# A change to a kernel

A Trainium2 kernel in raw Bass. Each change is traced through the code before it is run; then its result is given, and at the end why.

## The inputs

From the reference program:

~~~python
D_MODEL = 1024
BATCH = 1
SEQ = 256
DEPTH = 1
HEAD_DIM = 64
N_HEADS_MIX = 8
BRANCH_WIDTH = N_HEADS_MIX * HEAD_DIM
N_BRANCHES = 3
IDX_HEADS = 16
IDX_DIM = 64
TOPK_MAX = 256
Q_BLOCK = 128
D_FF = 4 * D_MODEL
LN_EPS = 1e-5
DEEPNORM_ALPHA = (2.0 * DEPTH) ** 0.25
DEEPNORM_BETA = (8.0 * DEPTH) ** -0.25
FORGET_BIAS_MEAN = 3.0
IN_SIZES = (
    BRANCH_WIDTH, BRANCH_WIDTH, BRANCH_WIDTH,
    IDX_HEADS * IDX_DIM, IDX_DIM, IDX_HEADS,
    BRANCH_WIDTH, BRANCH_WIDTH, BRANCH_WIDTH,
    N_HEADS_MIX,
    BRANCH_WIDTH, BRANCH_WIDTH, BRANCH_WIDTH,
    N_BRANCHES * D_MODEL,
)
V_SECTIONS = (2, 8, 12)
IN_COLS = sum(IN_SIZES)
CHUNK = 64
EPS = 1e-6
HG_HEADS = 8
HG_DK = 128
HG_DV = D_MODEL // HG_HEADS
HG_WIDTH_K = HG_HEADS * HG_DK
HG_WIDTH_V = HG_HEADS * HG_DV
GDN_QK_HEADS = 8
GDN_V_HEADS = 16
GDN_DK = 128
GDN_DV = 128
GDN_WIDTH_K = GDN_QK_HEADS * GDN_DK
GDN_WIDTH_V = GDN_V_HEADS * GDN_DV
CONV_K = 4
D_FF_2 = 2816
IN_WIDTH = sum(IN_SIZES_2)
def setup_inputs(seed=0):
    out = dict(first_inputs(seed))
    for name, value in second_inputs(seed + 1).items():
        if name != "x":
            out[name + "_2"] = value
    return out
def setup_inputs(seed=0):
    import zlib
    import numpy as np
    out = dict(_drawn_inputs(seed))
    spreads = {}
    factors = {'b_forget': 59.528,
     'hgrn_lb_logits_2': 3.314,
     'hgrn_out_norm_2': 4.25,
     'gdn_out_norm_2': 3.673,
     'ffn2_norm_2': 3.152}
    for name, (base, spread) in spreads.items():
        noise = np.random.default_rng([zlib.crc32(name.encode()), seed]).standard_normal(out[name].shape)
        drawn = base * np.exp(spread * noise) if base else spread * noise
        out[name] = __import__('jax').numpy.asarray(drawn.astype(out[name].dtype))
    for name, factor in factors.items():
        out[name] = (out[name] * factor).astype(out[name].dtype)
    return out
~~~

## The kernel

This version passes the check below. Parts that the changes do not touch are left out, as marked.

~~~python
from contextlib import ExitStack
import concourse.bass as bass
from concourse import mybir
ALU = mybir.AluOpType
ACT = mybir.ActivationFunctionType
AX_X = mybir.AxisListType.X
F32 = mybir.dt.float32
F32R = mybir.dt.float32r
I32 = mybir.dt.int32
ds = bass.ds
P = 128
T = 256
TT = T // P
D = 1024
KT = D // P
HD = 64
NH = 8
BW = NH * HD
# ... lines 19 to 33 left out
SIZES = (BW, BW, BW, IDXH * HD, HD, IDXH, BW, BW, BW, NH, BW, BW, BW, 3 * D)
# ... lines 35 to 38 left out
VH = 2 * GH
# ... lines 40 to 44 left out
LEVELS = 7
# ... lines 46 to 64 left out
def emit(nc, ctx, a, out):
    def sb(name, shape, dt=F32):
        return ctx.enter_context(nc.sbuf_tensor(name, shape, dt))
    def sem(name):
        return ctx.enter_context(nc.semaphore(name))
# ... lines 70 to 77 left out
    ident = sb("ident", [P, P])
# ... lines 79 to 81 left out
    lmask = sb("lmask", [P, 7, P])
    lmask_t = sb("lmask_t", [P, 7, P])
# ... lines 84 to 87 left out
    class Carver:
        def __init__(self):
            self.at = 0
        def __call__(self, n):
            self.at += n
            assert self.at <= ARENA, self.at
            return arena[:, self.at - n:self.at]
    def grid(ap, **sizes):
        names = " ".join(sizes)
        return ap.rearrange(f"p ({names}) -> p {names}", **sizes)
# ... lines 98 to 131 left out
    spare.at = ARENA - 2560
# ... lines 133 to 135 left out
    late.at = 24 * T + 64
# ... lines 137 to 145 left out
    keep.at = ARENA - 320
# ... lines 147 to 153 left out
    late_end = late.at
    mix = Carver()
    gates2 = grid(mix(16 * T), n=GH, b=2, t=T)
    o_h = grid(mix(GH * T), n=GH, t=T)
    hq, hk, hf, hb = (mix(T) for _ in range(4))
    dd = grid(mix(2 * T), b=2, t=T)
    kqd = grid(mix(2 * T), b=2, t=T)
    eh, hr = dd[:, 0, :], kqd[:, 0, :]
    sct = mix(3 * P)
    hv = grid(mix(T), i=TT, c=P)
    hsg = mix(T)
    hsq, hrs = mix(T), mix(T)
    hvt = hsq
    gbc = grid(mix(4 * P), i=TT, e=2, c=P)
    raw = grid(mix(4 * (T + 4)), n=4, t=T + 4)
    acc = grid(mix(4 * T), n=4, t=T)
    eg = raw.rearrange("p n t -> p (n t)")[:, 0:4 * T]
    cwt = grid(mix(4 * CONV), j=CONV, n=4)
    beta, nbeta = (grid(mix(TT * VH), i=TT, h=VH) for _ in range(2))
    gdec, gam = (grid(mix(TT * VH), i=TT, h=VH) for _ in range(2))
    gmx = mix(VH)
    abx = grid(mix(TT * 2 * VH), i=TT, h=2 * VH)
    ab_t = hrs
    abn = grid(mix(TT * VH), i=TT, h=VH)
    bst, nbst, gst = (grid(mix(4), i=TT, e=2) for _ in range(3))
    gmst = mix(2)
    vsd = grid(mix(4 * P), i=TT, e=2, c=P)
    lt = grid(mix(6 * P), e=2, k=3 * P)
    nt = grid(mix(4 * P), i=TT, e=2, c=P)
    mt = grid(mix(2 * P), e=2, c=P)
# ... lines 184 to 189 stand in the diff
    assert mix.at <= ARENA - 320 and late_end <= ARENA - 320, (mix.at, late_end)
    fin_row = rows[:, 0, :]
    gain1, gain_mix, gain2 = mrg, mrg2, mrg
    G = ctx.enter_context(nc.psum_tensor("G", [P, 2, 512], F32))
    M = ctx.enter_context(nc.psum_tensor("M", [P, 6, 512], F32))
    def ffbank(r):
        return G[:, r, :] if r < 2 else M[:, 5, :]
    def halved(ap, l, side):
        return ap.rearrange("p (n h s) -> p n h s", h=2, s=1 << l)[:, :, side, :]
    def packed(ap, l):
        return ap.rearrange("p (n s) -> p n s", s=1 << l)
    def halved4(x, l, side):
# ... lines 202 to 207 stand in the diff
    par_loaded = sem("par_loaded")
    rows_loaded = sem("rows_loaded")
    gains_loaded = sem("gains_loaded")
    y_first, y_half = sem("y_first"), sem("y_half")
    summed0, half_summed, summed1 = sem("summed0"), sem("half_summed"), sem("summed1")
    normed0, half_normed, normed1 = sem("normed0"), sem("half_normed"), sem("normed1")
    ln_centred, ln_scaled = sem("ln_centred"), sem("ln_scaled")
    ln_rstd = [sem(f"ln_rstd{i}") for i in range(TT)]
    rms_rstd = [sem(f"rms_rstd{i}") for i in range(TT)]
    w_loaded = [sem(f"w_loaded{s}") for s in range(RING)]
    slot_passed = sem("slot_passed")
    waited = sem("waited")
    hi_ready = sem("hi_ready")
# ... lines 221 to 227 left out
        sem(n) for n in ("fg_ready", "fln_ready", "logf_ready", "cum_done", "c_ready"))
# ... lines 229 to 232 left out
        sem(n) for n in ("z_done", "sp_ready", "lom_ready", "later_done", "lb_ready", "ex_ready", "stick_ready"))
# ... lines 234 to 243 left out
        sem(n) for n in ("branch_used", "mrg_ready", "mh_ready", "ml_ready"))
    var_ready = sem("var_ready")
    ffr_ready, hh_ready, h_ready = (sem(n) for n in ("ffr_ready", "hh_ready", "h_ready"))
    stored = sem("stored")
    yh_used = sem("yh_used")
    vecs_loaded, vec_done, vec_ready = (sem(n) for n in ("vecs_loaded", "vec_done", "vec_ready"))
    ab_ready, abln_ready, g_ready, gsum_done, lb_exp = (
        sem(n) for n in ("ab_ready", "abln_ready", "g_ready", "gsum_done", "lb_exp"))
    hpv_done, hsq_ready, hss_done, hrs_ready, hfin, eh_ready, qk_ready = (
        sem(n) for n in ("hpv_done", "hsq_ready", "hss_done", "hrs_ready", "hfin", "eh_ready", "qk_ready"))
    f_ready, lnf_ready, dd_ready, lev_exp, wl_ready, lev_done, sc_used, hvt_done, hv_ready = (
        sem(n) for n in ("f_ready", "lnf_ready", "dd_ready", "lev_exp", "wl_ready", "lev_done", "sc_used", "hvt_done",
                         "hv_ready"))
    conv_ready, act_ready, sq_ready, ss_done, rs_ready, vt_done, v_ready, gbc_ready, gam_done, lt_pre, lt_ready = (
        sem(n) for n in ("conv_ready", "act_ready", "sq_ready", "ss_done", "rs_ready", "vt_done", "v_ready",
# ... lines 259 to 266 stand in the diff
        sem(n) for n in ("gsq_ready", "gss_done", "grs_ready", "og_ready", "ogh_ready", "ogl_ready"))
    gate_tanh, gate2_tanh = sem("gate_tanh"), sem("gate2_tanh")
    ohh_ready, ohl_ready, ym_ready, ymh_ready, yml_ready = (
        sem(n) for n in ("ohh_ready", "ohl_ready", "ym_ready", "ymh_ready", "yml_ready"))
    block = ctx.enter_context(nc.Block())
    w_in = a["w_in"][0].rearrange("(k p) c -> p k c", p=P)
    w_br = a["w_branch"][0].rearrange("i (k p) c -> i p k c", p=P)
    w_out = a["w_out"][0].rearrange("(k p) c -> p k c", p=P)
    w_f1 = a["w_ff1"][0].rearrange("(k p) c -> p k c", p=P)
    w_f2 = a["w_ff2"][0].rearrange("(k p) c -> p k c", p=P)
    w_up1, w_down1, w_in2, w_bh, w_bg, w_out2, w_up2, w_down2 = (
        a[name][0].rearrange("(k p) c -> p k c", p=P) for name in (
            "ffn1_w_in_2", "ffn1_w_out_2", "w_in_2", "w_branch_hgrn_2", "w_branch_gdn_2", "w_out_2",
# ... lines 280 to 287 left out
    def _(sp):
        def slot_free(c):
# ... lines 290 to 292 left out
            sp.sem_inc(slot_passed, 1)
# ... lines 294 to 310 left out
        for lo_, col, n in ((0, O_KI, HD), (HD, O_KI, HD + IDXH), (P + IDXH, O_FG, NH)):
# ... lines 312 to 412 left out
    def _(pool):
        b = [0]
        def done(ins):
            b[0] += 1
            ins.then_inc(built, 1)
        def settle():
            pool.wait_ge(built, b[0])
        def blocks02(ap):
            return ap.rearrange("p (b c) -> p b c", b=3)[:, 0:3:2, :]
        done(nc.gpsimd.memset(ident[:], 0.0))
        done(nc.gpsimd.memset(ones[:], 1.0))
        settle()
        done(nc.gpsimd.affine_select(out=ident[:], in_=ident[:], pattern=[[-1, P]], compare_op=ALU.not_equal,
                                     fill=1.0, base=0, channel_multiplier=1))
        done(nc.gpsimd.memset(tri[:], 1.0))
        done(nc.gpsimd.memset(below[:], 1.0))
        done(nc.gpsimd.memset(caus, 0.0))
        done(nc.gpsimd.memset(strict, 1.0))
        done(nc.gpsimd.memset(eps[:, 0:1], LN_EPS))
        done(nc.gpsimd.memset(eps[:, 1:2], RMS_EPS))
        for h in range(NH):
            done(nc.gpsimd.memset(slopes[:, h:h + 1], -(2.0 ** (-8.0 * (h + 1) / NH))))
        done(nc.gpsimd.memset(lmask[:], 0.0))
        done(nc.gpsimd.memset(lmask_t[:], 0.0))
        settle()
        done(nc.gpsimd.affine_select(out=tri[:], in_=tri[:], pattern=[[1, P]], compare_op=ALU.is_ge,
                                     fill=0.0, base=0, channel_multiplier=-1))
        done(nc.gpsimd.affine_select(out=below[:], in_=below[:], pattern=[[-1, P]], compare_op=ALU.is_gt,
                                     fill=0.0, base=0, channel_multiplier=1))
        done(nc.gpsimd.affine_select(out=blocks02(caus), in_=blocks02(caus), pattern=[[0, 2], [-1, P]],
                                     compare_op=ALU.is_ge, fill=NEG, base=0, channel_multiplier=1))
        done(nc.gpsimd.affine_select(out=blocks02(strict), in_=blocks02(strict), pattern=[[0, 2], [1, P]],
                                     compare_op=ALU.is_gt, fill=0.0, base=0, channel_multiplier=-1))
        done(nc.gpsimd.iota(dist[:, 0:P], pattern=[[-1, P]], base=0, channel_multiplier=1,
                            allow_small_or_imprecise_dtypes=True))
        done(nc.gpsimd.iota(dist[:, P:3 * P], pattern=[[-1, T]], base=P, channel_multiplier=1,
                            allow_small_or_imprecise_dtypes=True))
        def level(l):
            sz = 1 << l
            nb = P // (2 * sz)
            right = lmask[:, l, :].rearrange("p (n h s) -> p n h s", h=2, s=sz)[:, :, 1, :]
            left = lmask_t[:, l, :].rearrange("p (n h s) -> p n h s", h=2, s=sz)[:, :, 0, :]
            for view, base in ((right, 0), (left, -sz)):
                done(nc.gpsimd.memset(view, 1.0))
                settle()
                done(nc.gpsimd.affine_select(out=view, in_=view, pattern=[[-2 * sz, nb], [0, sz]],
                                             compare_op=ALU.is_ge, fill=0.0, base=base, channel_multiplier=1))
                settle()
                done(nc.gpsimd.affine_select(out=view, in_=view, pattern=[[2 * sz, nb], [0, sz]],
                                             compare_op=ALU.is_ge, fill=0.0, base=sz - 1 - base, channel_multiplier=-1))
        for l in range(LEVELS):
# ... lines 464 to 471 left out
    def _(act):
        def settle():
            nc.scalar.drain()
        def split(base, i=0, step=0):
# ... lines 476 to 481 left out
            if isinstance(c, int) and c == 0:
                nc.scalar.activation(small_cols(w_hi), small_cols(w_raw), ACT.Copy).then_inc(hi_ready, 1)
            else:
                nc.scalar.activation(w_hi[:, slot, :], w_raw[:, slot, :], ACT.Copy).then_inc(hi_ready, 1)
        def x_hi(n):
            for i in range(TT):
                for h in range(2):
                    act.wait_ge(xt_done, 4 * n + 2 * i + h + 1)
                    nc.scalar.activation(xa_hi[:, 4 * h:4 * h + 4, P * i:P * i + P], x_half(i, h), ACT.Copy).then_inc(xh_ready, 1)
# ... lines 491 to 509 left out
        def gate_copy(c, bank, tile):
            act.wait_ge(gemm_done, c + 1)
            nc.scalar.activation(gates[:, ds(tile, 2), :].rearrange("p n t -> p (n t)"), G[:, bank, :],
                                 ACT.Copy).then_inc(evac[bank], 1)
# ... lines 514 to 527 left out
        def pt_copy(n, bank, dst, p):
            act.wait_ge(pt_done[n], p + 1)
            nc.scalar.activation(dst, M[:, bank:bank + 2, 0:3 * P], ACT.Copy).then_inc(pt_ready[n], 1)
        def o_hi(n, bank, p):
            act.wait_ge(o_done[n], p + 1)
            nc.scalar.activation(xb_hi[:, ds(4 * n + p, 1), :].rearrange("p k t -> p (k t)"),
                                 M[:, bank, 0:T], ACT.Copy).then_inc(oh_ready[n], 1)
# ... lines 535 to 559 left out
        with act.Fori(0, 2) as half:
            for i in range(3):
                own = gates[:, ds(8 * i + half * 4, 4), :].rearrange("p n t -> p (n t)")
                nc.scalar.activation(own, own, ACT.Tanh, scale=0.5).then_inc(gate_tanh, 1)
                split(c0 + i + RING, half, 3)
            act.wait_ge(mrg_ready, half + 1)
            nc.scalar.activation(xa_hi[:, ds(half * 4, 4), :].rearrange("p k t -> p (k t)"), mrg,
                                 ACT.Copy, scale=0.5).then_inc(mh_ready, 1)
# ... lines 568 to 576 left out
        def ln_scale(n):
            act.wait_ge(ln_centred, n)
            settle()
            nc.scalar.activation(tmp[:, 0, :], tmp[:, 0, :], ACT.Copy, scale=stat[:, 34:35]).then_inc(ln_scaled, 1)
# ... lines 581 to 590 left out
        def ff_hi(r, turn):
            act.wait_ge(evac[r], EV_FF[r] + turn + 1)
            nc.scalar.activation(xb_hi[:, 2 * r:2 * r + 2, :].rearrange("p k t -> p (k t)"), ffs[:, r, :],
                                 ACT.Copy).then_inc(hh_ready, 1)
# ... lines 595 to 632 left out
        def ffn(c0, ev):
            def hidden(c, i, step, n, turn, tile):
# ... lines 635 to 637 left out
                nc.scalar.activation(xb_hi[:, tile, :], ffn_h[:, n, :], ACT.Copy).then_inc(hh_ready, 1)
# ... lines 639 to 683 left out
        def head(i, gemm, main):
# ... lines 685 to 691 left out
            def level_exp(l):
                if not main:
                    return
                act.wait_ge(dd_ready, l + (i - 1) * 8)
                buf = dd[:, l % 2, :]
                if l == 8:
                    nc.scalar.activation(buf[:, 0:P], buf[:, 0:P], ACT.Exp, scale=-1.0)
                    nc.scalar.activation(buf[:, P:T], hb[:, P:T], ACT.Exp).then_inc(lev_exp, 1)
                    return
                half = buf.rearrange("p (n h s) -> p n h s", h=2, s=1 << (l - 1))
                nc.scalar.activation(half[:, :, 0, :], half[:, :, 0, :], ACT.Exp, scale=-1.0)
                nc.scalar.activation(half[:, :, 1, :], half[:, :, 1, :], ACT.Exp).then_inc(lev_exp, 1)
            def z_copy(l):
# ... lines 705 to 712 stand in the diff
                act.wait_ge(hfin, k1)
                nc.scalar.activation(xa_hi[:, k0:k1, :], o_h[:, k0:k1, :], ACT.Copy).then_inc(ohh_ready, 1)
# ... lines 715 to 725 stand in the diff
            level_exp(3)
            y_copy(1)
            z_copy(2)
            split_j(0)
            level_exp(4)
            y_copy(2)
            z_copy(3)
            level_exp(5)
            y_copy(3)
            z_copy(4)
# ... lines 736 to 741 stand in the diff
            z_copy(6)
            level_exp(8)
            if main:
                act.wait_ge(wl_ready, i * 8)
            if gemm:
                chunk_done(2)
                nc.scalar.activation(eh, G[:, 1, T:2 * T], ACT.Exp, scale=-1.0).then_inc(eh_ready, 1)
                act.wait_ge(conv_ready, i + 1)
                nc.scalar.activation(acc, acc, ACT.Silu).then_inc(act_ready, 1)
                nc.scalar.activation(hq, G[:, 1, 0:T], ACT.Silu).then_inc(evac[1], 1)
            if main:
                act.wait_ge(evac[1], EV_HEADS[1] + 3 + (i - 1) * 3)
                nc.scalar.activation(hsg, hsg, ACT.Silu)
                act.wait_ge(evac[0], EV_HEADS[0] + 3 + (i - 1) * 3)
                nc.scalar.activation(sgz, sgz, ACT.Silu).then_inc(gate_ready, 1)
                own = gates2[:, ds(i - 1, 1), :, :].rearrange("p n b t -> p (n b t)")
                nc.scalar.activation(own, own, ACT.Tanh, scale=0.5).then_inc(gate2_tanh, 1)
# ... lines 759 to 762 left out
            if main:
# ... lines 764 to 771 left out
            if main:
# ... lines 773 to 781 left out
            if main:
                act.wait_ge(go_done, i)
                nc.scalar.activation(zi, M[:, 5, :].rearrange("p (i e c) -> p i e c", i=TT, e=2), ACT.Square).then_inc(gsq_ready, 1)
            split_j(3)
            if gemm:
                chunk_done(3)
                nc.scalar.activation(gates2[:, ds(i, 1), :, :].rearrange("p n b t -> p (n b t)"), G[:, 0, :], ACT.Copy
                                     ).then_inc(evac[0], 1)
            if gemm:
                act.wait_ge(vt_done, i + 1)
                nc.scalar.activation(vsd, M[:, 2, :].rearrange("p (i e c) -> p i e c", i=TT, e=2), ACT.Copy).then_inc(v_ready, 1)
                act.wait_ge(lt_pre, i + 1)
                nc.scalar.activation(lt, lt, ACT.Exp).then_inc(lt_ready, 1)
            if not gemm:
                split(FIRST["yh"] + RING)
            if main:
                act.wait_ge(gss_done, i)
                nc.scalar.activation(xi, M[:, 4, :].rearrange("p (i e c) -> p i e c", i=TT, e=2), ACT.Ln, scale=1.0 / P,
                                     bias=eps[:, 1:2])
                settle()
                nc.scalar.activation(xi, xi, ACT.Exp, scale=-0.5).then_inc(grs_ready, 1)
            if not gemm:
                split(FIRST["yh"] + 1 + RING)
            if main:
                act.wait_ge(og_ready, i)
                nc.scalar.activation(xb_hi[:, ds(i * 2 - 2, 2), :].rearrange("p k t -> p (k t)"),
                                     zi.rearrange("p i e c -> p (i e c)"), ACT.Copy).then_inc(ogh_ready, 1)
# ... lines 809 to 815 stand in the diff
                nc.scalar.activation(hv.rearrange("p i c -> p (i c)"), M[:, 1, 0:T], ACT.Copy).then_inc(hv_ready, 1)
        head(0, True, False)
        with act.Fori(1, GH) as i:
            head(i, True, True)
        head(GH, False, True)
        for c in range(FIRST["yh"] + 2, FIRST["wout2"] - 4):
            split(c + RING)
        for u in range(4):
            act.wait_ge(ym_ready, 2 * u + 2)
            nc.scalar.activation(xa_hi[:, 2 * u:2 * u + 2, :], o_h[:, 2 * u:2 * u + 2, :], ACT.Copy).then_inc(ymh_ready, 1)
            split(FIRST["wout2"] - 4 + u + RING)
        c0 = FIRST["wout2"]
# ... lines 828 to 840 left out
    def _(dve):
        v = nc.vector
        def settle():
            v.drain()
# ... lines 845 to 880 left out
        v.tensor_tensor(fgx, wi[:, :, IDXH:SMALL], bfor.unsqueeze(1).to_broadcast([P, TT, NH]), ALU.add)
# ... lines 882 to 941 left out
        def pair_copy(j, p, q_t, k_t):
            dve.wait_ge(gemm_done, c0 + j + 1 + p * 6)
            bank = (c0 + j) % 2
            v.tensor_scalar(q_t, G[:, bank, 0:T], HD ** -0.5, None, ALU.mult)
# ... lines 946 to 962 left out
        def both(ap):
            return ap.unsqueeze(1).to_broadcast([P, 2, ap.shape[-1]])
        for n in range(3):
            dve.sem_inc(ol_ready[n], 1)
        with dve.Fori(0, PAIRS) as p:
            v.tensor_copy(fbc, log_f[:, :, ds(p * 2, 2)].unsqueeze(3).to_broadcast([P, TT, 2, P])).then_inc(fbc_ready, 1)
# ... lines 969 to 1184 left out
        v.tensor_tensor(abx[:, :, 0:VH], abx[:, :, 0:VH], ab2[:, 1, :].unsqueeze(1).to_broadcast([P, TT, VH]), ALU.add)
# ... lines 1186 to 1189 left out
        v.scalar_tensor_tensor(out=gdec, in0=gdec, scalar=-1.0, in1=ab2[:, 0, :].unsqueeze(1).to_broadcast([P, TT, VH]),
                               op0=ALU.mult, op1=ALU.mult).then_inc(g_ready, 1)
        v.tensor_scalar(nbeta, beta, -1.0, None, ALU.mult)
        v.memset(zi, 0.0)
# ... lines 1194 to 1196 left out
        def delta_out(i):
            dve.wait_ge(grs_ready, i)
            v.scalar_tensor_tensor(out=zi.rearrange("p i e c -> p (i e c)"), in0=M[:, 5, :], scalar=vec[:, V_GN:V_GN + 1],
                                   in1=xi.rearrange("p i e c -> p (i e c)"), op0=ALU.mult, op1=ALU.mult)
            settle()
            v.tensor_tensor(zi.rearrange("p i e c -> p (i e c)"), zi.rearrange("p i e c -> p (i e c)"),
                            sgz.rearrange("p e t -> p (e t)"), ALU.mult).then_inc(og_ready, 1)
        def delta_out_low(i):
            dve.wait_ge(ogh_ready, i)
            low_of(xb_lo[:, ds(i * 2 - 2, 2), :].rearrange("p k t -> p (k t)"), zi.rearrange("p i e c -> p (i e c)"),
# ... lines 1207 to 1209 left out
        def head(i, gemm, main):
# ... lines 1211 to 1238 left out
            def middle(l):
                if l > 2 and not main:
                    return
                if l == 8:
                    v.tensor_tensor(dd[:, 0, 0:P], hb[:, 0:P], hb[:, P - 1:P].to_broadcast([P, P]), ALU.subtract
                                    ).then_inc(dd_ready, 1)
                    return
                sz = 1 << (l - 1)
                blocks = hb.rearrange("p (n s) -> p n s", s=2 * sz)
                v.tensor_tensor(dd[:, l % 2, :].rearrange("p (n s) -> p n s", s=2 * sz), blocks,
                                blocks[:, :, sz - 1:sz].to_broadcast([P, P // sz, 2 * sz]), ALU.subtract).then_inc(dd_ready, 1)
            def decayed(l):
                if not main:
                    return
                dve.wait_ge(lev_exp, l + (i - 1) * 8)
                sz = 1 << (l - 1)
                view = [ap.rearrange("p (n h s) -> p n h s", h=2, s=sz) for ap in (kqd[:, l % 2, :], hk, hq, dd[:, l % 2, :])]
                v.tensor_tensor(view[0][:, :, 0, :], view[1][:, :, 0, :], view[3][:, :, 0, :], ALU.mult)
                v.tensor_tensor(view[0][:, :, 1, :], view[2][:, :, 1, :], view[3][:, :, 1, :], ALU.mult).then_inc(wl_ready, 1)
            def scored(l):
                if not main:
# ... lines 1260 to 1263 left out
                if l == 0:
                    v.tensor_tensor(sct[:, 0:T].rearrange("p (i c) -> p i c", i=2), ps.rearrange("p (i c) -> p i c", i=2),
                                    ident[:].unsqueeze(1).to_broadcast(both_b), ALU.mult).then_inc(sc_used, 1)
                elif l == 8:
                    v.tensor_copy(sct[:, T:3 * P], ps[:, 0:P]).then_inc(sc_used, 1)
                else:
                    dve.sem_inc(waited, 1)
                    sz = 1 << (l - 1)
                    v.copy_predicated(halved(sct[:, 0:T], l - 1, 1).rearrange("p (i n) s -> p i n s", i=TT),
                                      halved(lmask[:, l - 1, :].bitcast(I32), l - 1, 1).unsqueeze(1).to_broadcast([P, TT, HD // sz, sz]),
                                      packed(ps[:, 0:P], l - 1).rearrange("p (i n) s -> p i n s", i=TT)).then_inc(sc_used, 1)
                settle()
            def inverse(l):
# ... lines 1277 to 1293 stand in the diff
                                       op0=ALU.mult, op1=ALU.mult)
                settle()
                v.tensor_tensor(o_h[:, ds(i - 1, 1), :].rearrange("p n t -> p (n t)"), hrs, hsg, ALU.mult).then_inc(hfin, 1)
            def o_low(k, k0, k1):
                dve.wait_ge(ohh_ready, k)
                low_of(xa_lo[:, k0:k1, :], o_h[:, k0:k1, :], xa_hi[:, k0:k1, :]).then_inc(ohl_ready, 1)
            if gemm:
                v.tensor_copy(cwt[:, :, 0], conv[:, :, ds(i, 1)].rearrange("p j n -> p (j n)"))
                v.tensor_copy(cwt[:, :, 1], conv[:, :, ds(i + GH, 1)].rearrange("p j n -> p (j n)"))
                v.tensor_copy(cwt[:, :, 2:4], conv[:, :, ds(i * 2 + 2 * GH, 2)])
                v.tensor_copy(gbc, gdec[:, :, ds(i * 2, 2)].unsqueeze(3).to_broadcast([P, TT, 2, P])).then_inc(gbc_ready, 1)
            decayed(1)
            scored(0)
# ... lines 1307 to 1313 left out
            if main:
# ... lines 1315 to 1355 left out
            if main:
# ... lines 1357 to 1368 left out
            if main:
# ... lines 1370 to 1385 left out
            if main and gemm:
                hgrn_out()
            if not main:
# ... lines 1389 to 1392 left out
            if gemm:
                settle()
                v.tensor_copy(bst, beta[:, :, ds(i * 2, 2)])
                v.tensor_copy(nbst, nbeta[:, :, ds(i * 2, 2)])
# ... lines 1397 to 1399 left out
            if gemm:
                if main:
                    dve.wait_ge(go_done, i)
                dve.wait_ge(gam_done, i + 1)
                for e in range(2):
                    for (b, col, sc) in ((0, 0, gst[:, 0, e:e + 1]), (1, 1, gmst[:, e:e + 1]), (2, 1, gst[:, 1, e:e + 1])):
                        ins = v.tensor_scalar(lt[:, e, P * b:P * b + P], m4(3)[:, col, e, :], sc, 0.0, ALU.subtract, ALU.min)
                ins.then_inc(lt_pre, 1)
                w_low_j(3)
                dve.wait_ge(lt_ready, i + 1)
                diag = lt.rearrange("p e (b c) -> p e b c", b=3)[:, :, 0:3:2, :]
                v.tensor_tensor(diag, diag, tri[:].unsqueeze(1).unsqueeze(1).to_broadcast([P, 2, 2, P]), ALU.mult)
                v.tensor_copy(yi, ident[:].unsqueeze(1).unsqueeze(1).to_broadcast([P, TT, 2, P]))
                settle()
# ... lines 1414 to 1428 stand in the diff
                v.drain().then_inc(y0_ready, 1)
            if main and gemm:
                delta_out_low(i)
            if gemm:
                dve.wait_ge(lnf_ready, i + 1)
                for b in range(TT):
                    v.tensor_tensor_scan(hb[:, P * b:P * b + P], ones[:], hf[:, P * b:P * b + P], 0.0, ALU.mult, ALU.add)
                chunk_done(4)
                v.tensor_copy(hvt, G[:, 1, 0:T])
                v.tensor_copy(hsg, G[:, 1, T:2 * T]).then_inc(evac[1], 1)
                settle()
                middle(1)
# ... lines 1441 to 1486 left out
    def _(pe):
        mm = nc.tensor.matmul
# ... lines 1489 to 1508 left out
        def col_gemm(slot, bank, widths=(P, P)):
# ... lines 1510 to 1553 left out
        def transposed(src, i, h):
            for k in range(4):
                at = P * (4 * h + k)
                ins = nc.tensor.transpose(x_half(i, h)[:, k, :], src[:, i, at:at + P], ident[:])
            ins.then_inc(xt_done, 1)
        def spin(count):
            for _ in range(count):
                mm(M[:, 4, 0:512], ident[:], lmask[:, 0:4, :].rearrange("p l c -> p (l c)"), start=True, stop=True)
# ... lines 1562 to 1576 left out
        for _ in range(12):
            mm(M[:, 4, 0:P], ident[:], ident[:], start=True, stop=True)
# ... lines 1579 to 1588 left out
        def dots(u):
# ... lines 1590 to 1593 left out
            for e in range(4):
                lo_ = HD * (e % 2)
                q = qi_t[lo_:lo_ + HD, u % 2, T * (e // 2):T * (e // 2) + T]
                k = ki_t[lo_:lo_ + HD, :]
# ... lines 1598 to 1602 left out
        for i in range(TT):
            ins = nc.tensor.transpose(M[:, 4, SMALL * i:SMALL * i + SMALL], wi_t[0:SMALL, P * i:P * i + P],
                                      ident[0:SMALL, 0:SMALL])
# ... lines 1606 to 1631 left out
        def scores(n, bank, q, k, p):
            for e in range(2):
                lo_ = HD * e
                mm(M[:, bank + e, 0:P], q[lo_:lo_ + HD, 0:P], k[lo_:lo_ + HD, 0:P], start=True, stop=True)
                ins = mm(M[:, bank + e, P:3 * P], q[lo_:lo_ + HD, P:T], k[lo_:lo_ + HD, :], start=True, stop=True)
            ins.then_inc(sc_done[n], 1)
        def prob_t(n, bank, lg, p):
            pe.wait_ge(prob_ready[n], p + 1)
            for e in range(2):
                for b in range(3):
                    ins = nc.tensor.transpose(M[:, bank + e, P * b:P * b + P], lg[:, e, P * b:P * b + P], ident[:])
            ins.then_inc(pt_done[n], 1)
        def values(n, bank, v0, v1, pt):
            for e in range(2):
                o = M[HD * e:HD * e + HD, bank, 0:T]
                mm(o, v0[:, HD * e:HD * e + HD], pt[:, e, 0:T], start=True, stop=False)
                ins = mm(o[:, P:T], v1[:, HD * e:HD * e + HD], pt[:, e, T:3 * P], start=False, stop=True)
            ins.then_inc(o_done[n], 1)
        with pe.Fori(0, PAIRS) as p:
# ... lines 1651 to 1654 left out
            for e in range(2):
                lo_ = HD * e
                mm(M[:, 4 + e, 0:T], ks_t[lo_:lo_ + HD, 0:P], qs_t[lo_:lo_ + HD, :], start=True, stop=True)
                ins = mm(M[:, 4 + e, T:3 * P], ks_t[lo_:lo_ + HD, P:T], qs_t[lo_:lo_ + HD, P:T], start=True, stop=True)
# ... lines 1659 to 1721 left out
        nc.tensor.transpose(M[:, 4, 0:VECS], vec_rows[0:VECS, :], ident[0:VECS, 0:VECS])
        nc.tensor.transpose(M[:, 4, P:2 * P], conv_rows, ident[:]).then_inc(vec_done, 1)
# ... lines 1724 to 1801 left out
        def ab_turned():
            pe.wait_ge(ab_copied, 1)
            for i in range(TT):
                at = 2 * VH * i
                ins = nc.tensor.transpose(M[:, 5, at:at + 2 * VH], ab_t[0:2 * VH, P * i:P * i + P],
                                          ident[0:2 * VH, 0:2 * VH])
# ... lines 1808 to 1814 left out
        def sum_squares_g(i):
            pe.wait_ge(gsq_ready, i)
            mm(M[:, 4, :], ones[:], zi.rearrange("p i e c -> p (i e c)"), start=True, stop=True).then_inc(gss_done, 1)
        def yh_part(tile, k0, k1):
            c = FIRST["yh"] + tile // 2
            if k0 == 0:
# ... lines 1821 to 1823 left out
                elif tile in (4, 5):
                    pe.wait_ge(evac[tile - 4], EV_Y[tile - 4] + 1)
                elif tile in (6, 7):
                    pe.wait_ge(yh_used, tile - 5)
            wh, wl = cols(w_hi, c % RING), cols(w_lo, c % RING)
            at = P * (tile % 2)
            for k in range(k0, k1):
                ins = three(yh_bank(tile), (wh[:, k, at:at + P], wl[:, k, at:at + P]), (xa_hi[:, k, :], xa_lo[:, k, :]),
                            k == 0, k == KT - 1)
            if k1 == KT and tile % 2 == 1:
                ins.then_inc(gemm_done, 1)
        def early_yh(n):
            parts = [(tile, k) for tile in range(3) for k in range(GH - 1)]
            if n == 2:
                pe.wait_ge(ohl_ready, 1)
            for tile, k in parts[EARLY[n][0]:EARLY[n][1]] if n in EARLY else ():
                yh_part(tile, k, k + 1)
        EARLY = {2: (0, 2), 3: (2, 4), 4: (4, 6), 5: (6, 8), 6: (8, 10), 7: (10, 12), 8: (12, 14), 9: (14, 16),
                 10: (16, 18), 11: (18, 19), 12: (19, 20), 13: (20, 21)}
        def head(i, gemm, main):
            def quarter(n):
                if not gemm:
                    return early_yh(n)
                j, n = n // 4, n % 4
                slot, bank = (c0 + j) % RING, (j + 1) % 2
                if n == 0:
                    weights_ready(c0 + j + i * 6)
                    pe.wait_ge(evac[bank], EV_HEADS[bank] + j // 2 + i * 3)
                wh, wl = cols(w_hi, slot), cols(w_lo, slot)
                t = n // 2
                for k in range(4 * (n % 2), 4 * (n % 2) + 4):
                    ins = three(G[:, bank, T * t:T * t + T], (wh[:, k, P * t:P * t + P], wl[:, k, P * t:P * t + P]),
                                (xa_hi[:, k, :], xa_lo[:, k, :]), k == 0, k == KT - 1)
                if n == 3:
                    ins.then_inc(gemm_done, 1)
            def level(l):
                if not main:
# ... lines 1861 to 1864 left out
                else:
                    pe.wait_ge(wl_ready, l + (i - 1) * 8)
                    pe.wait_ge(sc_used, l + (i - 1) * 9)
                    left = right = kqd[:, l % 2, :]
                if l == 8:
                    mm(M[:, 0, 0:P], left[:, 0:P], right[:, P:T], start=True, stop=True).then_inc(lev_done, 1)
                    return
                for b in range(TT):
                    blk = slice(P * b, P * b + P)
                    if l == 0:
                        ins = mm(M[:, 0, blk], left[:, blk], right[:, blk], start=True, stop=True)
                    else:
# ... lines 1877 to 1889 stand in the diff
                if l == 1:
# ... lines 1891 to 1911 stand in the diff
                        ins = nc.tensor.transpose(M[:, 5, at:at + P], xi[:, b, e, :], ident[:])
# ... lines 1913 to 1920 stand in the diff
                inv_w(l)
                quarter(2 * l - 1)
                if not main and l == 1:
                    ab_turned()
                if 2 * l - 1 in at_quarter:
                    level(at_quarter[2 * l - 1])
            quarter(12)
# ... lines 1928 to 1934 stand in the diff
                pe.wait_ge(sc_used, i * 9)
                pe.wait_ge(hv_ready, i)
                mm(M[:, 1, 0:P], hv[:, 0, :], sct[:, 0:P], start=True, stop=True)
                mm(M[:, 1, P:T], hv[:, 1, :], sct[:, P:T], start=True, stop=False)
                mm(M[:, 1, P:T], hv[:, 0, :], sct[:, T:3 * P], start=False, stop=True).then_inc(hpv_done, 1)
            quarter(13)
            def sum_squares():
                pe.wait_ge(hsq_ready, i)
                mm(M[:, 1, T:2 * T], ones[:], hsq, start=True, stop=True).then_inc(hss_done, 1)
            if main and not gemm:
                sum_squares()
            if main:
# ... lines 1947 to 1951 left out
            if main:
                pe.wait_ge(r1_ready, i)
                for e in range(2):
                    ins = mm(M[:, 3, T + P * e:T + P * e + P], yi[:, 1, e, :], r1[:, e, :], start=True, stop=True)
# ... lines 1956 to 1960 left out
            if main and gemm:
                sum_squares()
            if main:
                pe.wait_ge(vn1_ready, i)
                for e in range(2):
                    o = M[:, 5, T * e:T * e + T]
                    mm(o, vn0[:, e, :], lt[:, e, 0:T], start=True, stop=False)
                    ins = mm(o[:, P:T], vn1[:, e, :], lt[:, e, T:3 * P], start=False, stop=True)
# ... lines 1969 to 1977 left out
            if gemm:
                pe.wait_ge(rs_ready, i + 1)
                for b in range(TT):
                    for e in range(2):
                        ins = nc.tensor.transpose(M[:, 2, T * b + P * e:T * b + P * e + P], acc[:, 2 + e, P * b:P * b + P],
                                                  ident[:])
                ins.then_inc(vt_done, 1)
            if main and gemm:
# ... lines 1986 to 1999 left out
            if gemm:
                pe.wait_ge(y0_ready, i + 1)
                for b in range(TT):
                    for e in range(2):
                        at = T * b + P * e
                        ins = nc.tensor.transpose(M[:, 4, at:at + P], yi[:, b, e, :], ident[:])
                ins.then_inc(t_done, 1)
            quarter(23)
            if gemm:
                pe.wait_ge(evac[1], EV_HEADS[1] + 3 + i * 3)
                for b in range(TT):
                    ins = nc.tensor.transpose(M[:, 1, P * b:P * b + P], hvt[:, P * b:P * b + P], ident[:])
# ... lines 2012 to 2053 left out
def kernel(**inputs):
# ... lines 2055 to 2059 left out
    for name in _INS:
        arrays[f"in_{name}"] = _np.ascontiguousarray(inputs[name])
        aps[name] = nc.dram_tensor(f"in_{name}", arrays[f"in_{name}"].shape, F32, kind="ExternalInput").ap()
# ... lines 2063 to 2066 left out
~~~

## The check

Each version is built for the chip and then run in the instruction-level simulator with its race detector on. The run must end, and the outputs must be finite and agree with the reference within bounds. A version can fail by a data race, a semaphore race, a deadlock, NaN or inf, wrong values, a read of memory that it has not written, or a refusal by the build. The simulator fills memory that was never written with NaN and refuses most reads of bytes that still belong to an earlier tile. The race detector takes semaphore waits and drains, with what follows from them, as order. Queue order serves between TensorE's matmuls and transposes, except in the row-tile case below; on another engine it does not order a compute instruction's write after an earlier compute instruction's read, whatever the distance. It also counts as data races, when nothing orders them, two engines on one PSUM bank and 32-partition quadrant, reads included; two matmuls from different row tiles of one tiling mode into one bank and quadrant; and two Pool instructions in which different Q7 cores both read or both write the same 16 partitions, the cores being counted from each operand's start partition. A wait on an engine's compute instruction covers its earlier compute instructions. Most reads of SBUF or PSUM bytes last written under another tensor's name are refused, padding included.

## Change 1, to the kernel above

~~~diff
--- before.py
+++ after.py
@@ -184,6 +184,10 @@
     xi = grid(mix(4 * P), i=TT, e=2, c=P)
     yi = grid(mix(4 * P), i=TT, e=2, c=P)
     zi = grid(mix(4 * P), i=TT, e=2, c=P)
+    xc = grid(mix(2 * P), i=TT, e=2, c=HD)
+    ntq = nt.rearrange("p i e c -> p (i e c)").rearrange("p (i h e c) -> p i h e c", i=TT, h=2, e=2)
+    yc = grid(yi.rearrange("p i e c -> p (i e c)")[:, 0:2 * P], i=TT, c=P)
+    zc = grid(zi.rearrange("p i e c -> p (i e c)")[:, 0:2 * P], h=2, i=TT, e=2, s=HD // 2)
     vn0, vn1 = (grid(mix(2 * P), e=2, c=P) for _ in range(2))
     r1 = vn1
     sgz = grid(mix(2 * T), e=2, t=T)
@@ -202,6 +206,8 @@
         return halved(x.rearrange("p i e c -> p (i e c)"), l, side).rearrange("p (x n) s -> p x n s", x=4)
     def x_half(i, h):
         return M[:, 2 * i + h, :].rearrange("p (k t) -> p k t", t=P)
+    def quad(ap, side):
+        return ap[HD * side:HD * side + HD, :, :, HD * side:HD * side + HD]
     def yh_bank(tile):
         return (G[:, 0, 0:T], G[:, 1, 0:T], M[:, 2, 0:T], M[:, 0, 0:T])[tile % 4]
     x_loaded = [sem(f"x_loaded{i}") for i in range(TT)]
@@ -259,8 +265,8 @@
                          "gbc_ready", "gam_done", "lt_pre", "lt_ready"))
     qn_ready, kq_done, y0_ready, t_done, t_ready, gate_ready = (
         sem(n) for n in ("qn_ready", "kq_done", "y0_ready", "t_done", "t_ready", "gate_ready"))
-    zz_done, zc_ready, ww_done, wt_done, xx_ready, yy_ready, yt_done = (
-        sem(n) for n in ("zz_done", "zc_ready", "ww_done", "wt_done", "xx_ready", "yy_ready", "yt_done"))
+    zz_done, zc_ready, ww_done, wt_done, xx_ready, yy_ready, yt_done, xf_ready = (
+        sem(n) for n in ("zz_done", "zc_ready", "ww_done", "wt_done", "xx_ready", "yy_ready", "yt_done", "xf_ready"))
     vn0_done, vn0_ready, cross_done, r1_ready, vn1_done, vn1_ready, go_done = (
         sem(n) for n in ("vn0_done", "vn0_ready", "cross_done", "r1_ready", "vn1_done", "vn1_ready", "go_done"))
     gsq_ready, gss_done, grs_ready, og_ready, ogh_ready, ogl_ready = (
@@ -705,8 +711,12 @@
                 if not main:
                     return
                 act.wait_ge(zz_done, l + (i - 1) * 6)
-                nc.scalar.activation(halved(zi.rearrange("p i e c -> p (i e c)"), l, 0), packed(M[:, 3, 0:T], l),
-                                     ACT.Copy).then_inc(zc_ready, 1)
+                if l < LEVELS - 1:
+                    nc.scalar.activation(zc.rearrange("p h i e s -> p h (i e s)"), M[:, 3:5, 0:P], ACT.Copy
+                                         ).then_inc(zc_ready, 1)
+                else:
+                    nc.scalar.activation(zi[HD:P, :, :, 0:HD].rearrange("p i e c -> p (i e) c"),
+                                         M[HD:P, 3, 0:T].rearrange("p (x c) -> p x c", x=4), ACT.Copy).then_inc(zc_ready, 1)
             def o_hi(k0, k1):
                 if k0 == 0:
                     act.wait_ge(gemm_done, FIRST["yh"])
@@ -715,11 +725,24 @@
             def y_copy(l):
                 if not main:
                     return
-                act.wait_ge(yt_done, l + (i - 1) * 5)
-                nc.scalar.activation(halved(yi.rearrange("p i e c -> p (i e c)"), l, 1), halved(M[:, 5, :], l, 1),
-                                     ACT.Copy).then_inc(yy_ready, 1)
+                act.wait_ge(yt_done, l + 1 + (i - 1) * 6)
+                if l == 0:
+                    nc.scalar.activation(yc.rearrange("p i c -> p (i c)"), M[:, 5, 0:T], ACT.Copy).then_inc(yy_ready, 1)
+                elif l < LEVELS - 2:
+                    nc.scalar.activation(halved(yc.rearrange("p i c -> p (i c)"), l, 1), halved(M[:, 5, 0:T], l, 1),
+                                         ACT.Copy).then_inc(yy_ready, 1)
+                else:
+                    nc.scalar.activation(yi.rearrange("p i e c -> p (i e c)"), M[:, 5, :], ACT.Copy).then_inc(yy_ready, 1)
+            def spread():
+                if not main:
+                    return
+                act.wait_ge(xx_ready, 4 + (i - 1) * 5)
+                for side in range(2):
+                    ins = nc.scalar.activation(quad(xi, side), xc[HD * side:HD * side + HD, :, :, :], ACT.Copy)
+                ins.then_inc(xf_ready, 1)
             level_exp(1)
             z_copy(1)
+            y_copy(0)
             if not gemm:
                 o_hi(0, GH - 1)
             level_exp(2)
@@ -736,6 +759,7 @@
             level_exp(6)
             y_copy(4)
             z_copy(5)
+            spread()
             split_j(1)
             level_exp(7)
             y_copy(5)
@@ -809,7 +833,10 @@
             split_j(4)
             if gemm:
                 act.wait_ge(t_done, i + 1)
-                nc.scalar.activation(xi, M[:, 4, :].rearrange("p (i e c) -> p i e c", i=TT, e=2), ACT.Copy).then_inc(t_ready, 1)
+                for side in range(2):
+                    ins = nc.scalar.activation(xc[HD * side:HD * side + HD, :, :, :],
+                                               quad(M[:, 4, :].rearrange("p (i e c) -> p i e c", i=TT, e=2), side), ACT.Copy)
+                ins.then_inc(t_ready, 1)
             split_j(5)
             if gemm:
                 act.wait_ge(hvt_done, i + 1)
@@ -1277,17 +1304,26 @@
                 if not main:
                     return
                 sz = 1 << l
-                shape = [P, 4, HD // sz, sz]
                 if l < LEVELS - 1:
+                    if l == LEVELS - 2:
+                        dve.wait_ge(xf_ready, i)
                     dve.wait_ge(ww_done, l + (i - 1) * 5)
                     dve.sem_inc(waited, 1)
-                    v.copy_predicated(halved4(xi, l, 0), halved(lmask_t[:, l, :].bitcast(I32), l, 0).unsqueeze(1).to_broadcast(shape),
-                                      packed(M[:, 4, 0:T], l).rearrange("p (x n) s -> p x n s", x=4)).then_inc(xx_ready, 1)
+                    for side in range(2):
+                        own = slice(HD * side, HD * side + HD)
+                        new = M[own, 1:5, 32 * side:32 * side + 32].rearrange("p x (n s) -> p x n s", s=sz)
+                        if l == LEVELS - 2:
+                            old = quad(xi, side)[:, :, :, 0:32].rearrange("p i e (n s) -> p (i e) n s", s=sz)
+                        else:
+                            old = halved(xc[own, :, :, :].rearrange("p i e c -> p (i e c)"), l, 0
+                                         ).rearrange("p (x n) s -> p x n s", x=4)
+                        ins = v.copy_predicated(old, halved(lmask_t[own, l, own].bitcast(I32), l, 0).unsqueeze(1)
+                                                .to_broadcast([HD, 4, 32 // sz, sz]), new)
+                    ins.then_inc(xx_ready, 1)
                 else:
                     dve.wait_ge(wt_done, i)
-                    dve.sem_inc(waited, 1)
-                    v.copy_predicated(halved4(yi, l, 1), halved(lmask[:, l, :].bitcast(I32), l, 1).unsqueeze(1).to_broadcast(shape),
-                                      packed(M[:, 5, 0:T], l).rearrange("p (x n) s -> p x n s", x=4)).then_inc(yy_ready, 1)
+                    v.tensor_copy(yi[0:HD, :, :, HD:P].rearrange("p i e c -> p (i e) c"),
+                                  M[0:HD, 5, 0:T].rearrange("p (x c) -> p x c", x=4)).then_inc(yy_ready, 1)
             def hgrn_out():
                 dve.wait_ge(hrs_ready, i)
                 v.scalar_tensor_tensor(out=hrs, in0=M[:, 1, 0:T], scalar=vec[:, V_HN:V_HN + 1], in1=hrs,
@@ -1414,15 +1450,23 @@
             if main and gemm:
                 delta_out(i)
             if gemm:
+                settle()
+                for side in range(2):
+                    v.memset(xi[HD * side:HD * side + HD, :, :, HD - HD * side:P - HD * side], 0.0)
                 dve.wait_ge(kq_done, i + 1)
                 kk = M[:, 2, 0:3 * P].rearrange("p (b c) -> p b c", b=3)
                 for e in range(2):
                     for b in range(TT):
-                        v.scalar_tensor_tensor(out=nt[:, b, e, :], in0=kk[:, 2 * b, :], scalar=nbst[:, b, e:e + 1],
-                                               in1=lt[:, e, 2 * P * b:2 * P * b + P], op0=ALU.mult, op1=ALU.mult)
+                        v.scalar_tensor_tensor(out=ntq[:, b, :, e, :], in0=kk[:, 2 * b, :].rearrange("p (h c) -> p h c", h=2),
+                                               scalar=nbst[:, b, e:e + 1],
+                                               in1=lt[:, e, 2 * P * b:2 * P * b + P].rearrange("p (h c) -> p h c", h=2),
+                                               op0=ALU.mult, op1=ALU.mult)
                 v.tensor_tensor(mt, kk[:, 1, :].unsqueeze(1).to_broadcast([P, 2, P]), lt[:, :, P:T], ALU.mult)
                 settle()
-                v.copy_predicated(yi, lmask[:, 0, :].bitcast(I32).unsqueeze(1).unsqueeze(1).to_broadcast([P, TT, 2, P]), nt)
+                for b in range(TT):
+                    v.copy_predicated(yi[:, b, :, :].rearrange("p e (h c) -> p e h c", h=2),
+                                      lmask[:, 0, :].bitcast(I32).rearrange("p (h c) -> p h c", h=2).unsqueeze(1)
+                                      .to_broadcast([P, 2, 2, HD]), ntq[:, b, :, :, :].rearrange("p h e c -> p e h c"))
                 for e in range(2):
                     ins = v.scalar_tensor_tensor(out=lt[:, e, :], in0=M[:, 3, 0:3 * P], scalar=QSCALE, in1=lt[:, e, :],
                                                  op0=ALU.mult, op1=ALU.mult)
@@ -1877,13 +1921,6 @@
                         ins = mm(packed(M[:, 0, HD * b:HD * b + HD], l - 1), left[:, blk], halved(right[:, blk], l - 1, 1),
                                  start=True, stop=True)
                 ins.then_inc(lev_done, 1)
-            def four(out_bank, lhs, rhs, l, side, done):
-                for b in range(TT):
-                    for e in range(2):
-                        at = P * b + HD * e
-                        ins = mm(packed(M[:, out_bank, at:at + HD], l), lhs[:, b, e, :], halved(rhs[:, b, e, :], l, side),
-                                 start=True, stop=True)
-                ins.then_inc(done, 1)
             def inv_z(l):
                 if not main:
                     return
@@ -1891,21 +1928,48 @@
                     pe.wait_ge(t_ready, i)
                 else:
                     pe.wait_ge(xx_ready, l - 1 + (i - 1) * 5)
-                four(3, nt, xi, l, 0, zz_done)
+                if l == LEVELS - 1:
+                    pe.sem_inc(waited, 1)
+                for b in range(TT):
+                    for side in range(2):
+                        if l == LEVELS - 1:
+                            ins = mm(M[HD:P, 3, P * b + HD * side:P * b + HD * side + HD], ntq[0:HD, b, 1, side, :],
+                                     xi[0:HD, b, side, 0:HD], start=True, stop=True)
+                        else:
+                            own = slice(HD * side, HD * side + HD)
+                            x = xc[own, b, :, :].rearrange("p e (n h s) -> p (e n) h s", h=2, s=1 << l)[:, :, 0, :]
+                            ins = mm(packed(M[:, 3 + side, HD * b:HD * b + HD], l),
+                                     ntq[own, b, side, :, :].rearrange("p e c -> p (e c)"), x, start=True, stop=True)
+                ins.then_inc(zz_done, 1)
             def inv_w(l):
                 if not main:
                     return
                 pe.wait_ge(zc_ready, l + (i - 1) * 6)
-                if l > 1:
-                    pe.wait_ge(yy_ready, l - 1 + (i - 1) * 6)
-                if l < LEVELS - 1:
-                    four(4, yi, zi, l, 0, ww_done)
+                pe.wait_ge(yy_ready, l + (i - 1) * 7)
+                if l == LEVELS - 1:
+                    pe.sem_inc(waited, 1)
+                for b in range(TT):
+                    for e in range(2):
+                        if l == LEVELS - 1:
+                            at = P * b + HD * e
+                            ins = mm(M[0:HD, 5, at:at + HD], zi[HD:P, b, e, 0:HD], yi[HD:P, b, e, HD:P], start=True, stop=True)
+                        else:
+                            own = slice(HD * e, HD * e + HD)
+                            ins = mm(M[:, 1 + 2 * b + e, 0:HD].rearrange("p (h s) -> p h s", h=2), yc[own, b, :],
+                                     zc[own, :, b, e, :], start=True, stop=True)
+                ins.then_inc(ww_done if l < LEVELS - 1 else wt_done, 1)
+            def inv_t(l):
+                if not main:
+                    return
+                if l == 0:
+                    pe.wait_ge(t_ready, i)
                 else:
-                    four(5, zi, yi, l, 1, wt_done)
-            def inv_t(l):
-                if not main or l == 0:
+                    pe.wait_ge(xx_ready, l + (i - 1) * 5)
+                if l < LEVELS - 2:
+                    for b in range(TT):
+                        ins = nc.tensor.transpose(M[:, 5, P * b:P * b + P], xc[:, b, :, :].rearrange("p e c -> p (e c)"), ident[:])
+                    ins.then_inc(yt_done, 1)
                     return
-                pe.wait_ge(xx_ready, l + (i - 1) * 5)
                 for b in range(TT):
                     for e in range(2):
                         at = T * b + P * e
@@ -1913,8 +1977,11 @@
                 ins.then_inc(yt_done, 1)
             at_quarter = {0: 0, 1: 1, 2: 2, 4: 3, 5: 4, 7: 5, 8: 6, 10: 7, 11: 8}
             for l in range(1, LEVELS):
-                inv_t(l - 1)
+                if l > 1:
+                    inv_t(l - 1)
                 inv_z(l)
+                if l == 1:
+                    inv_t(0)
                 quarter(2 * l - 2)
                 if 2 * l - 2 in at_quarter:
                     level(at_quarter[2 * l - 2])
@@ -1928,7 +1995,7 @@
             if not main:
                 sums_of_g()
             if main:
-                pe.wait_ge(yy_ready, i * 6)
+                pe.wait_ge(yy_ready, i * 7)
                 for e in range(2):
                     ins = mm(M[:, 3, P * e:P * e + P], yi[:, 0, e, :], vsd[:, 0, e, :], start=True, stop=True)
                 ins.then_inc(vn0_done, 1)
~~~

### Trace

1. Hunks in order.
   - Carving: adds `xc` (256 columns), view `ntq` over `nt`, `yc` over the first 256 columns of `yi`, and `zc` over the first 256 of `zi`.
   - `quad(ap, side)` selects a diagonal 64x64 quadrant.
   - Semaphore `xf_ready` is added.
   - `z_copy`: l<6 reads M banks 3 and 4, columns 0:128. l=6 reads M[64:128, 3].
   - `y_copy`: gains l=0, and `yt_done` goes to 6 per head. `spread()` copies `xc` into the diagonal of `xi`.
   - ACT's `t_ready` copy now fills `xc`.
   - DVE `inverse`: l<6 reads M banks 1 to 4. l=6 is a copy from M[0:64, 5].
   - DVE zeroes the off-diagonal quadrants of `xi` and writes `nt` through `ntq`.
   - PE: `four` is removed, and `inv_z`, `inv_w` and `inv_t` are rewritten. `inv_w` writes banks 1, 2, 3 and 4.
   - The PE loop issues `inv_t(0)` after `inv_z(1)`. The wait before `vn0` becomes `yy_ready, i * 7`.

2. Counts per head.
   - `yt_done`: `inv_t(0..5)` gives 6, and `y_copy(l)` waits l+1+(i-1)*6.
   - `yy_ready`: `y_copy(0..5)` gives 6 and `inverse(6)` gives 1, so 7. `inv_w(l)` waits l+(i-1)*7, which is `y_copy(l-1)`; for l=6 that is `y_copy(5)`. The last wait, i*7, matches.
   - `xx_ready` is 5 per head, `zz_done` 6, `zc_ready` 6, `ww_done` 5, `xf_ready` 1, `wt_done` 1. All agree with their waits.

3. Could the new order deadlock? ACT runs z_copy(1), y_copy(0). PE issues inv_z(1), inv_t(0), both needing only `t_ready, i`. `spread` needs `xx_ready` 4, made by inverse(4), which does not need `xf_ready`. Inverse(5) needs `xf_ready, i`, which comes from `spread`. No cycle shows.

4. Shapes.
   - `inv_z` at l=1: `xc[own,b]` as (e n) h s, side 0, is [64, 32, 2]. The output `packed` over 64 columns is [128, 32, 2]. At l=5 both are 2 by 32. The stationary operand is [64, 128].
   - `z_copy` puts bank 3+side into `zc`'s h, with columns (b, e, s) of 128. `inv_w` reads `zc[own e, :, b, e, :]`, [64, 2, 32], against `yc[own e, b, :]`.
   - `yc` rows are (e, c) and its columns (side, r), so M[64*side + r, 1+2b+e, 32*side + s] is the wanted diagonal part.
   - DVE reads exactly `M[own, 1:5, 32*side:32*side+32]`, x = (b, e), with mask [64, 4, 32/sz, sz]. These match.
   - l=6: the product of `ntq[0:64, b, 1, e]` and `xi[0:64]` lands at partitions 64:128 of bank 3. `zi[64:128]` times `yi[64:128, 64:128]` then lands at 0:64 of bank 5. Both fit the mathematics of the lower block.

5. Row tiles. Do two row tiles share a bank? In `inv_z`, side 0 (partitions 0:64) writes bank 3 and side 1 writes bank 4. In `inv_w`, e=0 writes banks 1 and 3 and e=1 writes banks 2 and 4. At l=6, each function uses one row tile only. No bank is shared by two row tiles at once, and `zc_ready` and `xx_ready` separate the phases on banks 3 and 4.

6. SBUF initialisation of `xi`. Off-diagonals: `memset` on partitions 0:64, columns 64:128, and on partitions 64:128, columns 0:64. Diagonals: `spread`. The memset follows `delta_out`'s read of `xi` through `settle()`. PE reads `xi` at inv_t(5), after `xx_ready` 5, a later DVE instruction. `xc` is fully written by the `t_ready` copies. Its rewrite at the end of a head follows `t_done`, which follows DVE's `xf_ready` wait, so `spread`'s reads are over. Nothing is unwritten.

7. `yi` and `zi` overlays. `y_copy(0)` overwrites `yi` after `yt_done`, which follows PE's earlier `yi` transposes on its in-order queue. `z_copy(1)` overwrites `zi` after `level_exp(1)` waited on a `dd_ready` that DVE raised after `delta_out_low`. Closed for a middle head.

8. Bank 1 is new to the inverse. The previous head's ACT copy `hv <- M[:, 1, 0:T]` precedes z_copy(1) on ACT, and inv_w(1) waits for `zc_ready`. `hgrn_out` on DVE precedes `y0_ready`. The later `M[:, 1, 0:P]` matmuls come after the inversion's last waits. Banks 4 and 5 at inv_z(1) and inv_t(0): the ACT reads precede `t_ready`, and `delta_out` precedes `y0_ready`. Closed.

9. Bank 2 is new too. Heads 1 to GH-1: the `vsd` copy and the `kk` reads belong to the previous head and are covered by `t_ready`. The next PE writes to bank 2 come after the inversion. These heads hold.

10. Head GH, `head(GH, False, True)`: `quarter(n)` returns `early_yh(n)`. `parts` holds 21 entries, seven per tile, so index 14 is (tile 2, k 0). `EARLY[9]` is (14, 16). `yh_bank(2)` is `M[:, 2, 0:T]`. So quarter(9) starts a `start=True` group in bank 2, all partitions, columns 0:256.

11. Is that apart from the new use of bank 2? The loop at l=5 issues quarter(8), level 6, `inv_w(5)`, quarter(9). `inv_w(5)` writes M[:, 2, 0:64] for b=0, e=1 and raises `ww_done`. DVE's inverse(5) waits for that `ww_done`, then reads `M[own, 1:5, ...]`, bank 2 included. PE's first wait on its end is `xx_ready, 5 + (i-1)*5` in `inv_t(5)`, at the top of l=6, after quarter(9). Before the change DVE read bank 4 alone here, so bank 2 was free.

12. Does a wait inside `yh_part(2, 0, 1)` close it? The printed branches cover tiles 4, 5, 6 and 7. Three lines at the head of `if k0 == 0` are left out and not altered by the diff. Before the change tile 2 had no reader of that kind to wait for. The weights of chunk yh+1 belong to earlier splits, since head GH's own splits begin at `FIRST["yh"] + RING`. No printed line orders quarter(9) after inverse(5).

13. Consequence: PE overwrites bytes that DVE is still to read, and both engines are in one bank and quadrant. The Trainium skill's PSUM page says that a TensorE write beside a VectorE access to one bank and quadrant is a collision, and that the hardware does not arbitrate. DVE's three-step start against PE's immediate next matmul makes the overlap expected.

14. Weighing. Counts, shapes, row tiles and initialisation agree. The growth of the arena cannot be totalled from the printed lines. The fault to be met first should be in the last head: unordered access to PSUM bank 2 between `early_yh(9)` and DVE's inverse(5), reported as a data race. Wrong values would only follow behind it. The doubt left is the unseen three lines.

Verdict before the run: it fails with a data race (chance of passing: 12 in 100).

### Result

The version failed with a data race.

~~~text
PsumBankConflict: PSUM bank conflict (core 0): DVE READ(M) and the earlier PE WRITE(M) both use PSUM bank 4, partitions 0-31, and nothing orders them: the earlier instruction is PE instruction #8106 and engine DVE is only synchronized with PE instructions through #8104.
Prior Instruction I-7931 :  PE Matmult out=[dt.float32@M_set+1024:[[3072, 128], [1, 256]]] in=[dt.float32r@xa_lo_set:[[2048, 128], [1, 256]], dt.float32r@w_hi_set+2048:[[6144, 128], [1, 128]]] start_tensor_calc=False stop_tensor_calc=False tile_size=(128, 128) tile_position=(0, 0) 
Current Instruction I-3348 : DVE CopyPredicated out=[dt.float32@arena_set+14494:[[17800, 64], [128, 4], [1, 32]]] in=[dt.int32@lmask_t_set+640:[[896, 64], [0, 4], [1, 32]], dt.float32@M_set+512:[[3072, 64], [512, 4], [1, 32]]] 
~~~

## Trying a fix

Step 11 found it: the message's PE write at M_set+1024 is `early_yh(9)` into `M[:, 2, 0:256]`; the DVE CopyPredicated, mask offset 640, is `inverse(5)`. Physical bank 4 is M's bank 2 after G's two. Tile 2 must start after `inv_t(5)` waits.

~~~diff
--- before.py
+++ after.py
@@ -1883,6 +1883,6 @@
             for tile, k in parts[EARLY[n][0]:EARLY[n][1]] if n in EARLY else ():
                 yh_part(tile, k, k + 1)
-        EARLY = {2: (0, 2), 3: (2, 4), 4: (4, 6), 5: (6, 8), 6: (8, 10), 7: (10, 12), 8: (12, 14), 9: (14, 16),
-                 10: (16, 18), 11: (18, 19), 12: (19, 20), 13: (20, 21)}
+        EARLY = {2: (0, 2), 3: (2, 4), 4: (4, 6), 5: (6, 8), 6: (8, 10), 7: (10, 12), 8: (12, 14),
+                 10: (14, 18), 11: (18, 19), 12: (19, 20), 13: (20, 21)}
         def head(i, gemm, main):
             def quarter(n):
~~~

Parts 14 and 15 move to quarter 10, behind the `xx_ready` wait in `inv_t(5)`, which covers both DVE reads of `inverse(5)`. The 21 parts keep their order and no semaphore count changes. Banks 3 and 5 serve the last level, so bank 2 stays free. The middle heads have already run through the new inversion without a report. What remains is a wrong value, or a fault later in the last head. Chance of passing: 88 in 100.

The patched version passed the check.

The run confirms that ordering tile 2 behind the reads of `inverse(5)` is enough for the check; level 6 of the inversion still follows, on banks 3 and 5; the patched version was not run on a chip. The patch cures the fault with no added wait, since `quarter(10)` already follows the `xx_ready` wait of `inv_t(5)`. In head `GH`, `quarter(9)` now issues no matmul, and `quarter(10)` issues four parts in place of two. The try says that tile 2 must start after the wait in `inv_t(5)`, but that is not the only place: a wait on `xx_ready, i * 5` before tile 2 in `quarter(9)` would give the same order (not run).

## Why change 1 failed

The deciding rule comes from the check: two engines on one PSUM bank and 32-partition quadrant need an order. Before the change the old `inverse(5)` read `M[:, 4, 0:T]` alone, so the same table was safe without a wait.

A chip could be harmed: where the two accesses overlap in time, the Trainium skill's PSUM page calls it a hardware collision, in which the reader mostly gets wrong data. Tile 2 can also overwrite columns 0:64 before they are read (not run).

The trace in hindsight. Steps 10 and 11 decided it, and both hold. One remark is false: step 14 says that the growth of the arena cannot be totalled, but the only carving added is `xc = grid(mix(2 * P), ...)`, 256 columns; what the printed lines leave open is whether the total fits. Since the version built and ran, it fits. Step 12 leaned on three left-out lines of `yh_part`; the message settles that nothing there orders the pair. Its remark that tile 2 "had no reader of that kind to wait for" before the change holds for the inversion: the removed lines of `z_copy`, `y_copy`, `inverse` and `four` use banks 3, 4 and 5 of `M` only. Step 9 also leans on left-out lines for bank 2 in the middle heads; the run that passed reports nothing there.

To carry over. When a change spreads an intermediate over more PSUM banks, check every access to those banks by another engine, reads included, above all in a last iteration that issues other work early. For each pair that shares a 32-partition quadrant, find the wait, or what follows from waits, that puts one access after the other.
